# Start-up of the layer-0 norm: load and spread of the conditioning vector, and the sum of squares of x

A Trainium2 kernel in Tile, reviewed for correctness before it was run.

## The reference

~~~python
import jax, jax.numpy as jnp
from jax import lax
import numpy as np
D_MODEL = 1024
BATCH = 1
SEQ = 512
DEPTH = 2
HEAD_DIM = 64
EPS = 1e-6
LRU_WIDTH = D_MODEL // 2
LRU_BLOCKS = 8
LRU_BLOCK = LRU_WIDTH // LRU_BLOCKS
LRU_CONV = 4
LRU_C = 8.0
SB_HEADS = 8
SB_WIDTH = SB_HEADS * HEAD_DIM
Q_BLOCK = 128
N_EVEN_SPLITS = 5
SWA_HEADS = D_MODEL // HEAD_DIM
SWA_KV_HEADS = 4
SWA_GROUP = SWA_HEADS // SWA_KV_HEADS
WINDOW = 128
D_FF = 2816
FFN_CONV = 3
N_EVEN = (DEPTH + 1) // 2
N_ODD = DEPTH // 2
kernel_name = "hybrid_rglru_stickbreak_swasink_convffn"
def rms_norm(x, g):
    xf = x.astype(jnp.float32)
    y = xf * lax.rsqrt(jnp.mean(xf * xf, axis=-1, keepdims=True) + EPS)
    return (y * g.astype(jnp.float32)).astype(x.dtype)
def causal_dwconv(x, w, b):
    k_width, ch = w.shape
    y = lax.conv_general_dilated(
        x, w[:, None, :].astype(x.dtype), window_strides=(1,),
        padding=[(k_width - 1, 0)], dimension_numbers=("NWC", "WIO", "NWC"),
        feature_group_count=ch)
    return y + b.astype(x.dtype)
def adaln_params(c, w, b):
    m = jax.nn.silu(c) @ w + b
    return [t[:, None, :] for t in jnp.split(m, 6, axis=-1)]
def rg_lru(x, wa, ba, wx, bx, lam):
    bsz, seq, width = x.shape
    xb = x.reshape(bsz, seq, LRU_BLOCKS, LRU_BLOCK)
    r = jax.nn.sigmoid((jnp.einsum("bsnk,nkj->bsnj", xb, wa).reshape(bsz, seq, width) + ba).astype(jnp.float32))
    i = jax.nn.sigmoid((jnp.einsum("bsnk,nkj->bsnj", xb, wx).reshape(bsz, seq, width) + bx).astype(jnp.float32))
    log_a = -LRU_C * r * jax.nn.softplus(-lam.astype(jnp.float32))
    a = jnp.exp(log_a)
    u = jnp.sqrt(-jnp.expm1(2.0 * log_a)) * (i * x.astype(jnp.float32))
    def combine(e1, e2):
        a1, b1 = e1
        a2, b2 = e2
        return a1 * a2, a2 * b1 + b2
    _, h = lax.associative_scan(combine, (a, u), axis=1)
    return h.astype(x.dtype)
def stick_breaking(q, k, v):
    bsz, seq, heads, dh = q.shape
    nb = seq // Q_BLOCK
    scale = 1.0 / np.sqrt(dh)
    qb = q.reshape(bsz, nb, Q_BLOCK, heads, dh).transpose(1, 0, 3, 2, 4)
    kh = k.transpose(0, 2, 1, 3)
    vh = v.transpose(0, 2, 1, 3)
    kpos = jnp.arange(seq)
    def block(args):
        qi, blk = args
        z = jnp.einsum("bhqd,bhkd->bhqk", qi, kh).astype(jnp.float32) * scale
        qpos = blk * Q_BLOCK + jnp.arange(Q_BLOCK)
        mask = kpos[None, :] < qpos[:, None]
        sp = jnp.where(mask, jax.nn.softplus(z), 0.0)
        rev = lax.cumsum(sp, axis=3, reverse=True)
        w = jnp.exp(jnp.where(mask, z - rev, -jnp.inf))
        return jnp.einsum("bhqk,bhkd->bhqd", w.astype(v.dtype), vh)
    out = lax.map(block, (qb, jnp.arange(nb)))
    return out.transpose(1, 0, 3, 2, 4).reshape(bsz, seq, heads * dh)
def swa_sinks(q, k, v, sinks):
    bsz, seq, _, dh = q.shape
    nb = seq // WINDOW
    scale = 1.0 / np.sqrt(dh)
    qb = q.reshape(bsz, nb, WINDOW, SWA_KV_HEADS, SWA_GROUP, dh)
    def banded(t):
        tb = t.reshape(bsz, nb, WINDOW, SWA_KV_HEADS, dh)
        prev = jnp.concatenate([jnp.zeros_like(tb[:, :1]), tb[:, :-1]], axis=1)
        return jnp.concatenate([prev, tb], axis=2)
    kk, vv = banded(k), banded(v)
    s = jnp.einsum("bnqkgd,bnjkd->bnkgqj", qb, kk).astype(jnp.float32) * scale
    i = jnp.arange(WINDOW)[:, None]
    j = jnp.arange(2 * WINDOW)[None, :]
    band = (j > i) & (j <= i + WINDOW)
    blk = jnp.arange(nb)[:, None, None]
    mask = band[None] & ((j >= WINDOW)[None] | (blk > 0))
    s = jnp.where(mask[None, :, None, None], s, -jnp.inf)
    sink = sinks.astype(jnp.float32).reshape(SWA_KV_HEADS, SWA_GROUP)[None, None, :, :, None, None]
    m = jnp.maximum(jnp.max(s, axis=-1, keepdims=True), sink)
    p = jnp.exp(s - m)
    p = p / (jnp.sum(p, axis=-1, keepdims=True) + jnp.exp(sink - m))
    out = jnp.einsum("bnkgqj,bnjkd->bnqkgd", p.astype(v.dtype), vv)
    return out.reshape(bsz, seq, SWA_HEADS * dh)
def conv_ffn(h, w_gate, w_up, conv_w, conv_b, w_down):
    a = causal_dwconv(h @ w_gate, conv_w, conv_b)
    return (jax.nn.silu(a) * (h @ w_up)) @ w_down
def setup_inputs(seed: int = 0) -> dict:
    key = jax.random.key(seed)
    ks = iter(jax.random.split(key, 40))
    def nrm(shape, scale):
        return jax.random.normal(next(ks), shape, jnp.float32) * scale
    d = D_MODEL
    u = jax.random.uniform(next(ks), (N_EVEN, LRU_WIDTH), jnp.float32, minval=0.9, maxval=0.999)
    a0 = u ** (1.0 / LRU_C)
    lam = jnp.log(a0) - jnp.log1p(-a0)
    return {
        "x": nrm((BATCH, SEQ, d), 1.0),
        "c": nrm((BATCH, d), 1.0),
        "ada_w": nrm((DEPTH, d, 6 * d), 0.5 * d ** -0.5),
        "ada_b": nrm((DEPTH, 6 * d), 0.02),
        "norm_mix_g": 1.0 + nrm((DEPTH, d), 0.02),
        "norm_ffn_g": 1.0 + nrm((DEPTH, d), 0.02),
        "ev_w_in": nrm((N_EVEN, d, N_EVEN_SPLITS * LRU_WIDTH), d ** -0.5),
        "ev_conv_w": nrm((N_EVEN, LRU_CONV, LRU_WIDTH), LRU_CONV ** -0.5),
        "ev_conv_b": nrm((N_EVEN, LRU_WIDTH), 0.02),
        "ev_wa": nrm((N_EVEN, LRU_BLOCKS, LRU_BLOCK, LRU_BLOCK), LRU_BLOCK ** -0.5),
        "ev_ba": nrm((N_EVEN, LRU_WIDTH), 0.02),
        "ev_wx": nrm((N_EVEN, LRU_BLOCKS, LRU_BLOCK, LRU_BLOCK), LRU_BLOCK ** -0.5),
        "ev_bx": nrm((N_EVEN, LRU_WIDTH), 0.02),
        "ev_lam": lam,
        "ev_qn_g": 1.0 + nrm((N_EVEN, HEAD_DIM), 0.02),
        "ev_kn_g": 1.0 + nrm((N_EVEN, HEAD_DIM), 0.02),
        "ev_w_out": nrm((N_EVEN, LRU_WIDTH + SB_WIDTH, d), (LRU_WIDTH + SB_WIDTH) ** -0.5),
        "od_w_in": nrm((N_ODD, d, (SWA_HEADS + 2 * SWA_KV_HEADS) * HEAD_DIM), d ** -0.5),
        "od_qn_g": 1.0 + nrm((N_ODD, HEAD_DIM), 0.02),
        "od_kn_g": 1.0 + nrm((N_ODD, HEAD_DIM), 0.02),
        "od_sinks": nrm((N_ODD, SWA_HEADS), 1.0),
        "od_w_out": nrm((N_ODD, SWA_HEADS * HEAD_DIM, d), (SWA_HEADS * HEAD_DIM) ** -0.5),
        "ffn_w_gate": nrm((DEPTH, d, D_FF), d ** -0.5),
        "ffn_w_up": nrm((DEPTH, d, D_FF), d ** -0.5),
        "ffn_conv_w": nrm((DEPTH, FFN_CONV, D_FF), FFN_CONV ** -0.5),
        "ffn_conv_b": nrm((DEPTH, D_FF), 0.02),
        "ffn_w_down": nrm((DEPTH, D_FF, d), D_FF ** -0.5),
    }
def reference(x, c, ada_w, ada_b, norm_mix_g, norm_ffn_g,
              ev_w_in, ev_conv_w, ev_conv_b, ev_wa, ev_ba, ev_wx, ev_bx, ev_lam,
              ev_qn_g, ev_kn_g, ev_w_out,
              od_w_in, od_qn_g, od_kn_g, od_sinks, od_w_out,
              ffn_w_gate, ffn_w_up, ffn_conv_w, ffn_conv_b, ffn_w_down):
    bsz, seq, _ = x.shape
    for layer in range(DEPTH):
        sh1, sc1, g1, sh2, sc2, g2 = adaln_params(c, ada_w[layer], ada_b[layer])
        h = rms_norm(x, norm_mix_g[layer]) * (1.0 + sc1) + sh1
        if layer % 2 == 0:
            e = layer // 2
            xr, gr, q, k, v = jnp.split(h @ ev_w_in[e], N_EVEN_SPLITS, axis=-1)
            xr = causal_dwconv(xr, ev_conv_w[e], ev_conv_b[e])
            hr = rg_lru(xr, ev_wa[e], ev_ba[e], ev_wx[e], ev_bx[e], ev_lam[e])
            ya = hr * jax.nn.gelu(gr)
            q = rms_norm(q.reshape(bsz, seq, SB_HEADS, HEAD_DIM), ev_qn_g[e])
            k = rms_norm(k.reshape(bsz, seq, SB_HEADS, HEAD_DIM), ev_kn_g[e])
            v = v.reshape(bsz, seq, SB_HEADS, HEAD_DIM)
            yb = stick_breaking(q, k, v)
            mix = jnp.concatenate([ya, yb], axis=-1) @ ev_w_out[e]
        else:
            o = layer // 2
            p = h @ od_w_in[o]
            q_w = SWA_HEADS * HEAD_DIM
            kv_w = SWA_KV_HEADS * HEAD_DIM
            q = rms_norm(p[..., :q_w].reshape(bsz, seq, SWA_HEADS, HEAD_DIM), od_qn_g[o])
            k = rms_norm(p[..., q_w:q_w + kv_w].reshape(bsz, seq, SWA_KV_HEADS, HEAD_DIM), od_kn_g[o])
            v = p[..., q_w + kv_w:].reshape(bsz, seq, SWA_KV_HEADS, HEAD_DIM)
            mix = swa_sinks(q, k, v, od_sinks[o]) @ od_w_out[o]
        x = x + g1 * mix
        h = rms_norm(x, norm_ffn_g[layer]) * (1.0 + sc2) + sh2
        x = x + g2 * conv_ffn(h, ffn_w_gate[layer], ffn_w_up[layer], ffn_conv_w[layer],
                              ffn_conv_b[layer], ffn_w_down[layer])
    return x
_drawn_inputs = setup_inputs
def setup_inputs(seed=0):
    import zlib
    import numpy as np
    out = dict(_drawn_inputs(seed))
    spreads = {}
    factors = {'norm_mix_g': 8.0,
     'norm_ffn_g': 6.561,
     'ev_conv_b': 3.915,
     'ev_ba': 8.0,
     'ev_bx': 8.0,
     'ev_qn_g': 8.0,
     'ev_kn_g': 8.0,
     'od_qn_g': 8.0,
     'od_kn_g': 8.0,
     'od_sinks': 64.0,
     'ffn_conv_b': 8.0}
    for name, (base, spread) in spreads.items():
        noise = np.random.default_rng([zlib.crc32(name.encode()), seed]).standard_normal(out[name].shape)
        drawn = base * np.exp(spread * noise) if base else spread * noise
        out[name] = __import__('jax').numpy.asarray(drawn.astype(out[name].dtype))
    for name, factor in factors.items():
        out[name] = (out[name] * factor).astype(out[name].dtype)
    return out
~~~

## The kernel before

This version passed the check below.

Parts that the change does not touch are left out, as marked.

~~~python
from contextlib import ExitStack
import numpy as np
import concourse.bass as bass
import concourse.tile as tile
from concourse import mybir
from concourse._compat import with_exitstack
F32 = mybir.dt.float32
F32R = mybir.dt.float32r
BF16 = mybir.dt.bfloat16
AF = mybir.ActivationFunctionType
ALU = mybir.AluOpType
P = 128
S = 512
D = 1024
KC = D // P
NB = S // P
DFF = 2816
NFF = DFF // P
PLAIN = (NFF, 4)
PAIRS = [tuple(range(n, NFF, 2)) for n in PLAIN]
NWS = [4 * len(p) + 3 for p in PAIRS]
DOWN_AT = ((9, 17), (10, 18))
EPS = 1e-6
NEG = -1.0e30
_COLS = {}
_n = 0
for _name, _w in (
    ("ada_b0", 48), ("nmg0", 8), ("pad", 8), ("ada_b1", 48), ("nmg1", 8), ("nfg0", 8), ("nfg1", 8),
    ("lam", 4), ("cw", 16), ("cb", 4), ("ba", 4), ("bx", 4),
    ("qg0", 1), ("kg0", 1), ("qg1", 1), ("kg1", 1),
    ("fw0", 66), ("fw1", 66), ("fb0", 22), ("fb1", 22), ("sinks", 16),
# ... lines 32 to 34 left out
NCOLS = _n
UNITS = {}
# ... lines 37 to 45 left out
NUNITS = _u
L0_OUT_STEPS = (5, 6, 8, 9)
L1_Q_STEPS = (1, 3, 5, 7)
L1_OUT_STEPS = (11, 13, 15, 17)
ADA_STEPS = (0, 1, 2, 1, 1)
FULL = slice(0, S)
HALVES = (slice(0, S // 2), slice(S // 2, S))
@with_exitstack
def trunk(ctx, tc, xT, cvec, cols, adaw, wu, ws, w6, gate, cst, cstb, outT):
    nc = tc.nc
    V, A, PE = nc.vector, nc.scalar, nc.tensor
    const = ctx.enter_context(tc.tile_pool(name="const", bufs=1))
    wpool = ctx.enter_context(tc.tile_pool(name="wpool", bufs=4))
    work = ctx.enter_context(tc.tile_pool(name="work", bufs=2))
    pmm = ctx.enter_context(tc.tile_pool(name="pmm", bufs=4, space=bass.MemoryType.PSUM))
    paux = ctx.enter_context(tc.tile_pool(name="paux", bufs=8 - 4, space=bass.MemoryType.PSUM))
    def mm_bank(name):
        return pmm.tile([P, 512], F32, tag="mm", name=name)
    def aux_bank(name):
        return paux.tile([P, 512], F32, tag="aux", name=name)
    def bank(sel, name):
        return aux_bank(name) if sel else mm_bank(name)
    def raw_tile(name):
        return wpool.tile([P, 1024], F32, tag="raw", name=name, bufs=3)
    def pin(i):
        return tc.keep_in_program_order(i)
    c_s = const.tile([P, D], F32, name="c_s")
    col = const.tile([P, NCOLS], F32, name="col")
    x = const.tile([P, KC, S], F32, name="x")
    hpool = ctx.enter_context(tc.tile_pool(name="hpool", bufs=1))
    def h_tiles(name):
        return [hpool.tile([P, KC, S], F32R, tag=f"h{i}", name=f"{name}_{i}") for i in range(2)]
    hh, hl = h_tiles("h0")
    cs = const.tile([P, 128 + 256 + 66], F32, name="cs")
    csb = const.tile([P, 256], BF16, name="csb")
    ident = cs[:, 0:128]
    eblk = cs[:, 128:194]
    mask1 = cs[:, 194:450]
    identb = csb[:, 0:128]
    maskb = csb[:, 128:256]
    ones = const.tile([P, P], F32, name="ones")
    zero = const.tile([P, 1], F32, name="zero")
    epst = const.tile([P, 1], F32, name="epst")
    gg = const.tile([P, 2], F32, name="gg")
    s8 = const.tile([P, 8], F32, name="s8")
    nsink = const.tile([P, 16], F32, name="nsink")
    dummy = const.tile([P, 1], F32, name="dummy")
    nsh = const.tile([P, KC], F32, name="nsh")
    nc.sync.dma_start(c_s, cvec.to_broadcast([P, D]))
    V.memset(ones, 1.0 / D)
    V.memset(zero, 0.0)
    V.memset(epst, EPS)
    def head_sums(st, s, c, i=0, first=True, last=True):
        PE.matmul(st[32 * c:32 * c + 32], eblk[:, 32 - i:64 - i], s, start=first, stop=last,
                  tile_position=(0, 32 * c))
    def head_columns(dst, st, nc_, name):
        n = 32 * nc_
        msb = work.tile([P, S], F32, tag="sd", name=f"msb_{name}", bufs=1)
        V.tensor_copy(msb[:n], st[:n])
        tq = aux_bank(f"tq_{name}")
        for t in range(NB):
            PE.transpose(tq[:, t * P:t * P + n], msb[:n, t * P:(t + 1) * P], ident[:n, :n])
        tv = tq.rearrange("p (t c i) -> p t c i", t=NB, c=4)[:, :, :nc_, :dst.shape[3]]
        A.activation(dst, tv, AF.Sqrt, bias=epst)
        V.reciprocal(dst, dst)
    def head_spread(b, d, c):
        e = work.tile([P, NB, P], F32, tag="sq", name=f"e_{c}")
        ev = e.rearrange("p t (i k) -> p t i k", i=2)
        src = d[:, :, c, 0:2].unsqueeze(3).to_broadcast([P, NB, 2, 64])
        A.activation(ev, src, AF.Copy)
        for t in range(NB):
            PE.matmul(b[:, t * P:(t + 1) * P], e[:, t], ident, start=True, stop=True)
    def C(name, i=0, w=1):
        o, n = _COLS[name]
        assert i + w <= n
        return col[:, o + i:o + i + w]
    def fetch(i):
        raw = raw_tile(f"raw_{i}")
        nc.sync.dma_start(raw, wu[i])
        return raw
    def prep(i, raw=None, pin=lambda i: i, into=None):
        raw = raw or fetch(i)
        if into is None:
            into = [wpool.tile([P, 1024], F32R, tag=t, name=f"{t}_{i}") for t in ("whi", "wlo")]
        hi, lo = into
        pin(A.activation(hi, raw, AF.Copy))
        pin(V.tensor_tensor(out=lo, in0=raw, in1=hi.bitcast(F32), op=ALU.subtract))
        return hi, lo
    pending = unit_order(0)
    ready = {}
    spare = {}
    def prep_spare(keys, tiles):
        for i, key in enumerate(keys):
            pending.remove(key)
# ... lines 140 to 161 left out
    def mm3(out, whi, wlo, rhi, rlo, first, last):
        PE.matmul(out, whi, rhi, start=first, stop=False)
        PE.matmul(out, whi, rlo, start=False, stop=False)
        return PE.matmul(out, wlo, rhi, start=False, stop=last)
    ada = const.tile([P, 2, 48], F32, name="ada")
    gs = const.tile([P, 4, KC], F32, name="gs")
    ada_q = [(l, s, m) for l in range(2) for s in (1, 0, 2, 4, 3, 5) for m in range(8)][16:]
    def ada_load(l, s, m):
        t = wpool.tile([P, 1024], F32, tag="adaw", name=f"adaw_{l}_{s}_{m}", bufs=2)
        nc.sync.dma_start(t, adaw[l, s * 8 + m])
        return t
    def ada_col(l, s, m, t):
        return V.tensor_tensor_reduce(
            out=t, in0=t, in1=c_s, scale=1.0, scalar=C(f"ada_b{l}", s * 8 + m),
            op0=ALU.mult, op1=ALU.add, accum_out=ada[:, l, s * 8 + m:s * 8 + m + 1])
    def ada_step(n=1):
        for _ in range(n):
# ... lines 179 to 186 left out
    def ada_ap(l, s, m, w=1):
        return ada[:, l, s * 8 + m:s * 8 + m + w]
    def make_gs(l, ffn, m=0, w=KC):
        g = C(("nfg" if ffn else "nmg") + str(l), m, w)
        V.scalar_tensor_tensor(
            out=gs[:, 2 * l + ffn, m:m + w], in0=ada_ap(l, 4 if ffn else 1, m, w), scalar=1.0,
            in1=g, op0=ALU.add, op1=ALU.mult)
    class Norm:
        def __init__(self, l, ffn):
            self.l, self.ffn, self.tag = l, ffn, f"{l}_{ffn}"
            self.acc = work.tile([P, S], F32, tag="acc", name=f"acc_{self.tag}", bufs=1)
            self.r = None
            self.place = None
        def square(self, m, sl, pin=lambda i: i):
            if m == 0:
                A.activation(self.acc[:, sl], x[:, 0, sl], AF.Square)
                return
            s = work.tile([P, S], F32, tag="sq", name=f"sq_{self.tag}_{m}_{sl.start}")
            pin(A.activation(s[:, sl], x[:, m, sl], AF.Square))
            V.tensor_tensor(out=self.acc[:, sl], in0=self.acc[:, sl], in1=s[:, sl], op=ALU.add)
        def rstd(self, sl, parts=None, pin=lambda i: i, b=None):
            parts = parts or [self.acc[:, sl]]
            self.b = b or aux_bank(f"ms_{self.tag}_{sl.start}")
            n = 2 * len(parts)
            for i, a_ in enumerate(parts):
                for j in range(2):
                    k = 2 * i + j
                    pin(PE.matmul(self.b[:, j:j + 1], a_[:, j * P:(j + 1) * P], ones[:, 0:1], start=k == 0, stop=k == n - 1))
            self.d = work.tile([P, 2], F32, tag="sd2", name=f"sd_{self.tag}_{sl.start}")
            pin(A.activation(self.d, self.b[:, 0:2], AF.Sqrt, bias=epst))
            pin(V.reciprocal(self.d, self.d))
        def spread(self, pin=lambda i: i):
            for j in range(2):
                pin(PE.matmul(self.b[:, 256 + j * P:256 + (j + 1) * P], self.d[:, j:j + 1].to_broadcast([P, P]), ident,
                              start=True, stop=True))
            return self.b[:, 256:512]
        def keep(self, b, sl, pin=lambda i: i):
            if self.r is None:
                self.r = work.tile([P, S], F32, tag="rstd", name=f"rstd_{self.tag}", bufs=1)
            pin(A.activation(self.r[:, sl], b, AF.Copy))
        def chunk(self, m, sl, r=None, pin=lambda i: i, between=lambda: None, then=lambda w: None):
            l, ffn = self.l, self.ffn
            if self.place is None:
                t = work.tile([P, S], F32, tag="ht", name=f"ht_{self.tag}_{m}_{sl.start}")[:, sl]
# ... lines 231 to 238 left out
            pin(V.scalar_tensor_tensor(out=hl[:, m, sl], in0=t, scalar=sh, in1=hh[:, m, sl].bitcast(F32),
                                       op0=ALU.add, op1=ALU.subtract))
            return w
        def half(self, sl, pin=lambda i: i):
            with tc.high_priority():
                b = self.spread(pin)
                for m in range(KC):
                    self.chunk(m, sl, b)
        def start(self, sl, pin=lambda i: i):
            with tc.high_priority():
                self.rstd(sl, None, pin)
    def preload(func):
        pin(A.activation(dummy, epst, func))
    def proj(bank, w, sl=FULL):
        for k in range(KC):
            ws = slice(k * P, (k + 1) * P)
            mm3(bank[:, sl], w[0][:, ws], w[1][:, ws], hh[:, k, sl], hl[:, k, sl], k == 0, k == KC - 1)
    def add_x(bank, l, s, m, sl):
        V.scalar_tensor_tensor(out=x[:, m, sl], in0=bank[:, sl], scalar=ada_ap(l, s, m), in1=x[:, m, sl],
                               op0=ALU.mult, op1=ALU.add)
    keep = ctx.enter_context(tc.tile_pool(name="keep", bufs=1))
    def kept(name, shape, dtype=F32R):
        return [keep.tile(shape, dtype, tag=f"y{i}", name=f"{name}_{i}") for i in range(2)]
    lay0 = ExitStack()
    pers = lay0.enter_context(tc.tile_pool(name="l0", bufs=1))
    q2 = [pers.tile([P, 4, S], F32R, name=f"q0_{i}") for i in range(2)]
    k2 = [pers.tile([P, 4, S], F32R, name=f"k0_{i}") for i in range(2)]
    kl = [pers.tile([P, 4, S], F32R, name=f"kl0_{i}") for i in range(2)]
    xcs = pers.tile([P, 2, 2, S], F32R, tag="v", name="xcs")
    rkq = pers.tile([P, NB, 4, 4], F32, name="rkq")
    nrq = pers.tile([P, NB, 4, 4], F32, name="nrq")
    first_w = kept("first_w", [P, 2, D], F32)
    first = {}
    def load_first(s, m):
        t = first_w[s][:, m % 2]
        nc.sync.dma_start(t, adaw[0, s * 8 + m])
        first[s, m] = t
    def first_col(s, m):
        return pin(ada_col(0, s, m, first[s, m]))
    qk_raw = {}
    def fetch_qk(m):
        load_first(1, m)
        load_first(0, m)
        qk_raw[m] = fetch(pending.pop(0))
    nc.gpsimd.dma_start(col[:, :64], cols[:, :64])
    nc.gpsimd.dma_start(cs[:, 0:128], cst[:, 0:128])
    for m in range(0, KC, 2):
        nc.sync.dma_start(x[:, m:m + 2], xT[:, m:m + 2])
    fetch_qk(0)
    fetch_qk(1)
    pin(A.activation(c_s, c_s, AF.Silu))
    preload(AF.Sqrt)
    nrm = Norm(0, 0)
    ms = aux_bank("ms0")
    warm = aux_bank("warm")
    def busy(n):
        for _ in range(n):
            pin(PE.matmul(warm[:, :P], ones, ones, start=True, stop=True))
    busy(34)
    with tc.high_priority():
        acc = None
        for m in range(0, KC, 2):
            s = wpool.tile([P, 2, S], F32, tag="whi", name=f"sq0_{m}")
            pin(A.activation(s, x[:, m:m + 2], AF.Square))
            pin(V.tensor_tensor(out=s[:, 0], in0=s[:, 0], in1=s[:, 1], op=ALU.add))
            if m in (2, 4):
                pin(V.tensor_tensor(out=s[:, 0], in0=s[:, 0], in1=acc, op=ALU.add))
            acc = s[:, 0]
            if m >= 4:
                for j in range(NB):
                    pin(PE.matmul(ms[:, j:j + 1], acc[:, j * P:(j + 1) * P], ones[:, 0:1], start=m + j == 4,
                                  stop=m + j == KC - 2 + NB - 1))
                busy(m // 2 - 2)
        sd = work.tile([P, NB], F32, tag="sd2", name="sd0")
        pin(A.activation(sd, ms[:, 0:NB], AF.Sqrt, bias=epst))
        first_col(1, 0)
        make_gs(0, 0, 0, 1)
        pin(V.reciprocal(sd, sd))
        first_col(0, 0)
        rb = aux_bank("rb0")
        for j in range(NB):
            pin(PE.matmul(rb[:, j * P:(j + 1) * P], sd[:, j:j + 1].to_broadcast([P, P]), ident, start=True, stop=True))
        busy(2)
        def first_weights():
            raw = qk_raw.pop(0)
            whi, wlo = (wpool.tile([P, 1024], F32R, tag=n, name=f"{n}_0") for n in ("whi", "wlo"))
            pin(V.tensor_copy(whi, raw))
            return whi, wlo, raw
        whi, wlo, raw = nrm.chunk(0, FULL, rb, pin, first_weights, lambda w:
                                  pin(V.tensor_tensor(out=w[1], in0=w[2], in1=w[0].bitcast(F32), op=ALU.subtract)))
        nrm.keep(rb, FULL, pin)
    def rg_tile(name):
        return pers.tile([P, S], F32, tag="rg", name=name, bufs=8)
    banks = [bank(b >= 4, f"qk{b}") for b in range(8)]
    def qk(m, w):
        for b in range(8):
            ws = slice(b * P, (b + 1) * P)
            mm3(banks[b], w[0][:, ws], w[1][:, ws], hh[:, m], hl[:, m], False, m == KC - 1)
    for a_, b_ in ((whi, hh), (wlo, hh), (whi, hl)):
        for b in range(8):
            PE.matmul(banks[b], a_[:, b * P:(b + 1) * P], b_[:, 0], start=a_ is whi and b_ is hh, stop=False)
    fetch_qk(2)
    for m in range(1, KC):
        first_col(1, m)
        make_gs(0, 0, m, 1)
        first_col(0, m)
        w = nrm.chunk(m, FULL, None, pin, lambda: prep(unit("l0_qk", m), qk_raw.pop(m), pin))
        if m == 1:
            nc.sync.dma_start(col[:, 64:], cols[:, 64:])
            nc.sync.dma_start(cs[:, 128:], cst[:, 128:])
            nc.sync.dma_start(csb, cstb)
        if m + 2 < KC:
            fetch_qk(m + 2)
        if m == 4:
            sp = softplus_exp(nc, const, C("lam", 0, 4))
            preload(AF.Sqrt)
        qk(m, w)
    prefetch(2)
    kraw = [rg_tile(f"kraw{c}") for c in range(4)]
    qlo = keep.tile([P, 4, S], F32R, tag="y0", name="qlo")
    st, done = None, []
    for pair in ((0, 1), (4, 5), (2, 3), (6, 7)):
        s = {}
        for b in pair:
            c = b % 4
            s[b] = work.tile([P, S], F32, tag="ht" if b < 4 else "sq", name=f"sqk_{b}", bufs=2)
            A.activation(s[b], banks[b], AF.Square)
            if b < 4:
# ... lines 367 to 382 left out
    for c in range(4):
        b = aux_bank(f"rk{c}")
        head_spread(b, rkq, c)
        kn = work.tile([P, S], F32, tag="ht", name=f"kn_{c}")
# ... lines 387 to 394 left out
    for pair in ((0, 1), (2, 3)):
        r, ig, a, xc, bg, ge = {}, {}, {}, {}, {}, {}
        for c in pair:
            bx = mm_bank(f"xr{c}")
            proj(bx, take(unit("l0_xr", c)))
            ada_step(ADA_STEPS[1])
            xc[c] = rg_tile(f"xc{c}")
            A.activation(xc[c], bx, AF.Identity, bias=C("cb", c), scale=C("cw", 12 + c))
            for s in (1, 2, 3):
                V.scalar_tensor_tensor(out=xc[c][:, s:], in0=bx[:, :S - s], scalar=C("cw", (3 - s) * 4 + c),
                                       in1=xc[c][:, s:], op0=ALU.mult, op1=ALU.add)
        for c in pair:
            xh, xl = (xcs[:, c % 2, i] for i in range(2))
            split(xh, xl, xc[c])
            graw = raw_tile(f"graw{c}")
            nc.sync.dma_start(graw[:, :256], gate[c])
            gw = work.tile([P, 2, 256], F32R, tag="sq", name=f"gw{c}")
            gwh, gwl = gw[:, 0], gw[:, 1]
            split(gwh, gwl, graw[:, :256])
            pr, pi = aux_bank(f"pr{c}"), aux_bank(f"pi{c}")
            for q, pb in ((0, pr), (1, pi)):
                mm3(pb, gwh[:, q * P:(q + 1) * P], gwl[:, q * P:(q + 1) * P], xh, xl, True, True)
            r[c] = rg_tile(f"r{c}")
            ig[c] = rg_tile(f"ig{c}")
# ... lines 419 to 421 left out
        for c in pair:
            bg[c] = mm_bank(f"gr{c}")
            proj(bg[c], take(unit("l0_gr", c)))
            ada_step(ADA_STEPS[2])
        for c in pair:
            a[c] = rg_tile(f"a{c}")
            pin(A.activation(a[c], r[c], AF.Exp, scale=s8[:, 4 + c:5 + c]))
            pin(A.activation(r[c], r[c], AF.Tanh, scale=s8[:, c:c + 1]))
        for c in pair:
            a2 = rg_tile(f"a2{c}")
            A.activation(a2, a[c], AF.Square)
            V.scalar_tensor_tensor(out=r[c], in0=a2, scalar=1.0, in1=r[c], op0=ALU.add, op1=ALU.mult)
        for c in pair:
            ge[c] = rg_tile(f"ge{c}")
            pin(A.activation(ge[c], bg[c], AF.Gelu_apprx_tanh))
        for c in pair:
            pin(A.activation(r[c], r[c], AF.Sqrt))
            V.tensor_tensor(out=ig[c], in0=ig[c], in1=r[c], op=ALU.mult)
            V.tensor_tensor_scan(out=a[c], data0=a[c], data1=ig[c], initial=0.0, op0=ALU.mult, op1=ALU.add)
            V.tensor_tensor(out=ge[c], in0=a[c], in1=ge[c], op=ALU.mult)
            split(yh[:, c], yl[:, c], ge[c])
    vb = [mm_bank(f"v{t}") for t in range(NB)]
    for u in range(4):
        w = take(unit("l0_v", u))
        for kk in range(2):
            k = 2 * u + kk
            sl = slice(kk * 512, (kk + 1) * 512)
            for t in range(NB):
                ts = slice(t * P, (t + 1) * P)
                mm3(vb[t], hh[:, k, ts], hl[:, k, ts], w[0][:, sl], w[1][:, sl], k == 0, k == KC - 1)
        ada_step(ADA_STEPS[3])
    wts = [hpool.tile([P, KC * S], F32, tag=f"h{i}", name=f"wt_{i}") for i in range(2)]
    slots = [wts[0][:, o:o + 1280] for o in (0, 1280, 2560)] + [wts[1][:, 2048 + o:2048 + o + 1280] for o in (0,)]
    vp = wts[1][:, 0:2048].rearrange("p (t n) -> p t n", t=NB)
    v = pers.tile([P, NB, 512], F32, tag="v", name="v0")
    V.memset(vp[0:1, 0], 0.0)
    for t in range(NB):
        A.activation(v[:, t], vb[t], AF.Copy)
    nc.sync.dma_start(vp[1:113], v[0:112])
    nc.sync.dma_start(vp[113:P], v[112:P - 1])
    nc.sync.dma_start(vp[0:1, 1:NB], v[P - 1:P, 0:NB - 1])
    def v_steps():
        for t in range(NB):
            V.tensor_tensor(out=v[:, t], in0=v[:, t], in1=vp[:, t], op=ALU.subtract)
    toff = (0, 512, 1024, 896)
    state = {}
    def att_z(h):
        c = h // 2
        wt = [rg_tile(f"w{h}_{i}") for i in range(3)]
        w = [wt[0][:, 0:128], wt[0][:, 128:384], wt[1][:, 0:384], wt[2]]
        for i in range(NB):
            n = P * (i + 1)
            qs = slice(i * P, (i + 1) * P)
            z = mm_bank(f"z{h}_{i}")
            PE.matmul(z[:, :n], q2[h % 2][:, c, qs], k2[h % 2][:, c, :n], start=True, stop=False)
            PE.matmul(z[:, :n], q2[h % 2][:, c, qs], kl[h % 2][:, c, :n], start=False, stop=False)
            PE.matmul(z[:, n - P:n], identb, maskb, start=False, stop=True)
            sm = rg_tile(f"sm{h}_{i}")
            A.activation(sm[:, :n], z[:, :n], AF.Sigmoid, scale=nrq[:, i, c, 2 + h % 2:3 + h % 2])
            A.activation(w[i], z[:, :n], AF.Sigmoid, scale=rkq[:, i, c, 2 + h % 2:3 + h % 2])
            V.tensor_tensor_scan(out=w[i][:, ::-1], data0=sm[:, 0:n][:, ::-1], data1=w[i][:, ::-1],
                                 initial=0.0, op0=ALU.mult, op1=ALU.add)
        state["w", h] = w
    def att_t(h):
        w = state.pop(("w", h))
        wt = slots[h % 4]
        for ji, js in enumerate(((0,), (1, 3), (2,))):
            tb = mm_bank(f"wt{h}_{js[0]}")
            o = 0
            base = toff[js[0]]
            for j in js:
                for i in range(j, NB):
                    PE.transpose(tb[:, o:o + P], w[i][:, j * P:(j + 1) * P], ident)
                    o += P
            copy((1, 0, 1)[ji], wt[:, base:base + o], tb[:, :o])
        state["t", h] = wt
    def att_o(c):
        wt = [state.pop(("t", 2 * c + i)) for i in range(2)]
        av = mm_bank(f"av{c}")
        for j in range(NB):
            n = S - j * P
            ws = slice(toff[j], toff[j] + n)
            for i in range(2):
                h = 2 * c + i
                PE.matmul(av[i * 64:i * 64 + 64, j * P:S], v[:, j, h * 64:(h + 1) * 64], wt[i][:, ws],
                          start=j == 0, stop=j == NB - 1, tile_position=(0, i * 64))
        split(q2[0][:, c], q2[1][:, c], av)
    def out_m(w, l, m, srch, srcl, sl=FULL, mid=None):
# ... lines 510 to 517 left out
    def out_unit(w, l, u, srch, srcl, sl=FULL, nrm=None):
        for m in (2 * u, 2 * u + 1):
            out_m(w, l, m, srch, srcl, sl)
            if nrm is not None:
                nrm.square(m, sl)
    def tail(nrm, run, ms, before=lambda: None):
        for m in ms:
            run(m, HALVES[0])
            nrm.square(m, HALVES[0], pin)
        preload(AF.Sqrt)
        before()
        def spread(i):
            pin(i)
            nrm.half(HALVES[0], pin)
        cut = len(ms) // 2
        for m in ms[:cut]:
            last = run(m, HALVES[1])
        pin(last)
        nrm.start(HALVES[0], pin)
        for m in ms[:cut]:
            nrm.square(m, HALVES[1], pin)
        for m in ms[cut:]:
            run(m, HALVES[1], spread if m == ms[-1] else None)
            nrm.square(m, HALVES[1], pin)
    def out_tail(l, srch, srcl, tiles, place=None):
# ... lines 543 to 570 left out
    def proj2(pairs, sl):
        for k in range(KC):
            ws = slice(k * P, (k + 1) * P)
            for b, w in pairs:
                mm3(b[:, sl], w[0][:, ws], w[1][:, ws], hh[:, k, sl], hl[:, k, sl], k == 0, k == KC - 1)
    def ffn(l, nrm, nxt=None, before=None, after=None, b11=None, b21=None):
        LO, HI = HALVES
        steps = PAIRS[l]
        NST, PL = len(steps), PLAIN[l]
        with tc.tile_pool(name=f"ffn{l}", bufs=2) as pool:
            G, ah, al = nc.gpsimd, {}, {}
            def act_tiles(name, shape=(P, S), dtype=F32R):
                return [pool.tile(list(shape), dtype, tag=t, name=f"{t}{name}", bufs=8 if NST else 9) for t in ("ah", "al")]
            def finish(f, bg, bu, sign):
                t = pool.tile([P, S], F32, tag="gt", name=f"gt{l}_{f}")
                A.activation(t, bg, AF.Identity, bias=C(f"fb{l}", f), scale=C(f"fw{l}", 44 + f))
                for s in (1, 2):
                    V.scalar_tensor_tensor(out=t[:, s:], in0=bg[:, :S - s], scalar=C(f"fw{l}", (2 - s) * 22 + f),
                                           in1=t[:, s:], op0=ALU.mult, op1=ALU.add)
                A.activation(t, t, AF.Silu)
                def close():
                    V.scalar_tensor_tensor(out=t, in0=bu, scalar=sign, in1=t, op0=ALU.mult, op1=ALU.mult)
# ... lines 593 to 605 left out
            class Item:
# ... lines 607 to 617 left out
                def tile(self):
# ... lines 619 to 622 left out
                    self.t = p.tile([P, 1024], F32, tag=self.tag, name=f"r_{self.name}", bufs=bufs)
                def load(self):
                    if self.t is None and self.base is None:
                        self.tile()
                        i = nc.sync.dma_start(self.t[:, :self.width], self.src)
                        if NST:
                            pin(i)
                def sum(self):
                    self.load()
                    if self.sums:
                        return
                    self.sums = True
                    if self.plus is not None:
                        G.dma_start(self.t, self.plus, accum_op=ALU.add)
                    elif self.base is not None:
                        for b in self.base:
                            b.sum()
                        self.tile()
                        G.tensor_tensor(out=self.t, in0=self.base[0].t, in1=self.base[1].t, op=ALU.add)
                        for b in self.base:
                            b.left -= 1
                def prep(self, pin=lambda i: i):
# ... lines 645 to 649 left out
                    hi, lo = (wpool.tile([P, 1024], F32R, tag=t, name=f"{t}_{self.name}") for t in ("whi", "wlo"))
# ... lines 651 to 669 left out
            if NST:
                n1 = pair_of(pool.tile([P, 2, 4, 256], F32R, tag="n1", name=f"n1_{l}", bufs=1))
            ks = [slice(0, 4), slice(4, 8)]
            p11, p21, p22, t4 = ([h[:, ks[k], sl] for h in (hh, hl)] for k, sl in ((0, LO), (1, LO), (1, HI), (0, HI)))
            def add_to(a, b):
                for i in range(2):
                    G.dma_start(a[i], b[i], accum_op=ALU.add)
            def split_form(dst, src, neg=False):
                for i in range(2):
                    hi, lo = (d[:, 2 * i:2 * i + 2] for d in dst)
                    pin(A.activation(hi, src[i], AF.Copy, scale=-1.0 if neg else 1.0))
                    if neg:
                        pin(V.scalar_tensor_tensor(out=lo, in0=src[i], scalar=-1.0, in1=hi.bitcast(F32),
# ... lines 683 to 688 left out
            def product(i, slot):
                w, b = blocks[i][slot].w, forms[slot]
                for j in range(2):
# ... lines 692 to 694 left out
                    if slot == "E":
                        s["x"] = mm_bank(f"x{l}_{i}_{j}")
                    out = s["x"][:, HI] if slot in "CF" else s["x"][:, LO] if slot == "E" else s["y"][:, LO]
                    for k in range(4):
                        o = j * 512 + k * P
                        m = [PE.matmul(out, w[a][:, o:o + P], b[c][:, k], start=slot in "AEF" and k + a + c == 0,
                                       stop=k == 3 and a == 1, skip_group_check=True) for a, c in ((0, 0), (0, 1), (1, 0))]
                        if j + k == 0:
                            first = m[0]
# ... lines 704 to 706 left out
                    if slot == "A":
                        s["p1"] = work.tile([P, S], F32, tag="sq", name=f"p1_{l}_{i}_{j}")
                        A.activation(s["p1"][:, LO], y[:, LO], AF.Copy)
                    elif slot == "F":
                        s["p5"] = work.tile([P, S], F32, tag="ht", name=f"p5_{l}_{i}_{j}")
                        A.activation(s["p5"][:, LO], x[:, HI], AF.Copy)
                        V.tensor_tensor(out=x[:, LO], in0=x[:, LO], in1=s["p1"][:, LO], op=ALU.add)
                    elif slot == "G":
                        V.tensor_tensor(out=x[:, HI], in0=y[:, LO], in1=s["p5"][:, LO], op=ALU.add)
                    elif slot == "B":
                        V.tensor_tensor(out=y[:, HI], in0=y[:, LO], in1=s["p5"][:, LO], op=ALU.add)
                    elif slot == "C":
                        s["close"] = finish(steps[i] + j, x, y, -1.0)
                    elif slot == "D":
                        s["close"]()
            def out_x(b, m, sl):
                add_x(b, l, 5, m, sl)
                if nxt is None:
                    nc.sync.dma_start(outT[:, m, sl], x[:, m, sl])
                elif sl is FULL:
                    nxt.square(m, sl)
# ... lines 728 to 756 left out
            clock = [0.0]
            def job(it, run, us, done=True):
                if it.at is None:
                    it.at = clock[0]
# ... lines 761 to 775 left out
            def downs(gi):
                for m in range(KC):
                    job(Item(f"d{l}_{gi}_{m}", wu[UNITS[f"d{l}"] + 8 * gi + m], "raw"),
                        lambda w, m=m: down(gi, m, w), 5.5)
# ... lines 780 to 801 left out
            job(tails[2], down_rest, 5.5)
            last = [Item(f"d{l}_2_{m}", w6[l * 4 + m - 4], "raw", 768) for m in range(4, KC)]
            for m in range(4, KC if nxt is None else KC - 2):
                sls = HALVES if m == KC - 1 else (FULL,)
                job(last[m - 4], lambda w, m=m, sls=sls: down_last(m, w, sls), 4.1)
            seen = []
# ... lines 808 to 813 left out
            def loads(c):
                now, full = order[c][0].at, set()
                for it in list(to_load):
                    if it.at - it.lead > now:
                        break
                    if it.t is None and (it.tag in full or not it.room()):
                        full.add(it.tag)
                        continue
                    it.load()
# ... lines 823 to 851 left out
            if NST:
                n2, t3 = (pair_of(t) for t in kept(f"forms{l}", [P, 2, 4, 256]))
                forms = {"A": p11, "B": t3, "C": p22, "D": t4, "E": p21, "F": n1, "G": n2}
                f11, f21 = twos(b11), twos(b21)
                def shift(t, ms, sign):
                    for i, m in enumerate(ms):
                        pin(A.activation(t[i // 2][:, i % 2], t[i // 2][:, i % 2], AF.Identity,
                                         bias=ada_ap(l, 3, m) if sign > 0 else nsh[:, m:m + 1], scale=sign))
                def make_n1():
                    for a, b in zip(f11, b12):
# ... lines 862 to 864 left out
                def make_n2():
                    for a, b in zip(f11, b22):
                        pin(V.tensor_tensor(out=a, in0=a, in1=b, op=ALU.add))
                    split_form(n2, f11, True)
                    shift(b12, range(4), -1.0)
                    shift(f21, range(4, 8), -1.0)
# ... lines 871 to 899 left out
            prefetch(2)
            tail(nxt, lambda m, sl, mid=None: down_last(m, last[m - 4].w, (sl,), mid), (KC - 2, KC - 1), before)
            return after()
    nrm1 = Norm(1, 0)
# ... lines 904 to 907 left out
    def kv_start():
        kb = [mm_bank(f"k1_{c}") for c in range(2)]
        vb = [bank(t >= 2, f"v1_{t}") for t in range(NB)]
        kw = [take(unit("l1_k", c), 1, pin) for c in range(2)]
        vw = [take(unit("l1_v", u)) for u in range(2)]
        for sl in HALVES:
# ... lines 914 to 918 left out
            for t in (0, 1) if sl is HALVES[0] else (2, 3):
                ts = slice(t * P, (t + 1) * P)
                for k in range(KC):
                    w, ws = vw[k // 4], slice(k % 4 * 256, (k % 4 + 1) * 256)
                    mm3(vb[t][:, :256], hh[:, k, ts], hl[:, k, ts], w[0][:, ws], w[1][:, ws], k == 0, k == KC - 1)
        return kb, vb
    hh, hl = h_tiles("h1")
# ... lines 926 to 928 left out
    fx = ctx.enter_context(tc.tile_pool(name="fx", bufs=1))
    b11, b21 = (fx.tile([P, 4, 256], F32, name=n) for n in ("b11", "b21"))
    lay1 = ExitStack()
    pl = lay1.enter_context(tc.tile_pool(name="l1", bufs=1))
    q2 = [pl.tile([P, KC, S], F32R, name=f"q1_{i}") for i in range(2)]
    oh, ol = q2
    kh, kl = kept("k1", [P, 4, S])
    v1 = pl.tile([P, NB, 256], F32, name="v1")
    rk = pl.tile([P, NB, 2, 2], F32, name="rk1")
    nrq = [pl.tile([P, NB, 4, 2], F32, name=f"nrq1_{i}") for i in range(2)]
    kraw = pl.tile([P, 2, S], F32, tag="sc", name="kraw1", bufs=3)
    st = aux_bank("stk1")
    s = [work.tile([P, S], F32, tag="sq", name=f"sqk1_{c}", bufs=2) for c in range(2)]
# ... lines 942 to 947 left out
    V.tensor_scalar(out=nsink, in0=C("sinks", 0, 16), scalar1=-1.0, scalar2=None, op0=ALU.mult)
    for t in range(NB):
        V.tensor_copy(v1[:, t], vb[t][:, :256])
    for c in range(2):
        b = aux_bank(f"rk1_{c}")
        head_spread(b, rk, c)
        kn = work.tile([P, S], F32, tag="ht", name=f"kn1_{c}")
# ... lines 955 to 962 left out
    def swa_s(kv, n):
# ... lines 964 to 970 left out
        for g in range(4):
            q = q2[g % 2][:, 2 * kv + g // 2, qs]
            PE.matmul(sv(g), q, kh[:, kv, k0:k0 + nk], start=True, stop=False)
            PE.matmul(sv(g), q, kl[:, kv, k0:k0 + nk], start=False, stop=True)
        sc = pl.tile([P, 4, 257], F32, tag="sc", name=f"sc{kv}_{n}", bufs=3)
        m8 = pl.tile([P, 12], F32, tag="m8", name=f"m8{kv}_{n}", bufs=3)
        ks = slice(256 - nk, 256)
        nc.gpsimd.tensor_copy(sc[:, :, 256:257], nsink[:, 4 * kv:4 * kv + 4].unsqueeze(2))
        for g in range(4):
            h = 4 * kv + g
            V.tensor_tensor_reduce(
                out=sc[:, g, ks], in0=sv(g), in1=mask1[:, ks], scale=nrq[h // 8][:, n, h // 2 % 4, h % 2:h % 2 + 1],
                scalar=nsink[:, h:h + 1], op0=ALU.add, op1=ALU.min, accum_out=m8[:, g:g + 1])
        for g in range(4):
# ... lines 985 to 992 left out
    def swa_t(kv, n):
        sc = state.pop(("s", kv, n))
        nkb = 1 if n == 0 else 2
        pt = [pl.tile([P, S], F32, tag="pt", name=f"pt{kv}_{n}_{i}", bufs=8) for i in range(nkb)]
# ... lines 997 to 1017 left out
    def q_proj(c):
# ... lines 1019 to 1023 left out
        s = work.tile([P, S], F32, tag="sq", name=f"sqq1_{c}", bufs=2)
# ... lines 1025 to 1042 left out
    DT, DO = 2, 3
# ... lines 1044 to 1077 left out
def softplus_exp(nc, pool, lam):
    V, A = nc.vector, nc.scalar
    t = pool.tile([P, 5, 4], F32, name="sp_t")
# ... lines 1081 to 1086 left out
def softplus8(nc, t, out):
    V = nc.vector
# ... lines 1089 to 1100 left out
def _layout(i):
# ... lines 1102 to 1104 left out
    parts = {
# ... lines 1106 to 1108 left out
        "qg0": np.tile(f["ev_qn_g"][0], 2)[:, None], "kg0": np.tile(f["ev_kn_g"][0], 2)[:, None],
        "qg1": np.tile(f["od_qn_g"][0], 2)[:, None], "kg1": np.tile(f["od_kn_g"][0], 2)[:, None],
# ... lines 1111 to 1173 left out
def kernel(**inputs):
# ... lines 1175 to 1178 left out
    for name, a in _layout(inputs).items():
        a = np.ascontiguousarray(a)
        arrays[name] = a
        args.append(nc.dram_tensor(name, a.shape, mybir.dt.from_np(a.dtype), kind="ExternalInput").ap())
    args.append(nc.dram_tensor("outT", (P, KC, S), F32, kind="ExternalOutput").ap())
# ... lines 1184 to 1189 left out
~~~

## The change

The conditioning vector is fetched as a single 4 KiB row instead of a 128-way broadcast DMA. The tensor engine spreads it over the partitions with a one-row matmul against `ones`, and Silu with `scale=float(D)` undoes the 1/D in `ones`. The sum of squares for the first norm is accumulated in PSUM over all four pairs of chunks, instead of being partly chained on the vector engine. The filler matmuls and the Sqrt table preload are moved to suit the new timing.

~~~diff
--- before.py
+++ after.py
@@ -90,9 +90,10 @@
     s8 = const.tile([P, 8], F32, name="s8")
     nsink = const.tile([P, 16], F32, name="nsink")
     dummy = const.tile([P, 1], F32, name="dummy")
     nsh = const.tile([P, KC], F32, name="nsh")
-    nc.sync.dma_start(c_s, cvec.to_broadcast([P, D]))
+    c_row = const.tile([1, D], F32, name="c_row")
+    nc.sync.dma_start(c_row, cvec)
     V.memset(ones, 1.0 / D)
     V.memset(zero, 0.0)
     V.memset(epst, EPS)
     def head_sums(st, s, c, i=0, first=True, last=True):
@@ -285,31 +286,30 @@
     for m in range(0, KC, 2):
         nc.sync.dma_start(x[:, m:m + 2], xT[:, m:m + 2])
     fetch_qk(0)
     fetch_qk(1)
-    pin(A.activation(c_s, c_s, AF.Silu))
-    preload(AF.Sqrt)
     nrm = Norm(0, 0)
     ms = aux_bank("ms0")
     warm = aux_bank("warm")
     def busy(n):
         for _ in range(n):
             pin(PE.matmul(warm[:, :P], ones, ones, start=True, stop=True))
-    busy(34)
+    busy(8)
+    for i in range(2):
+        cb = mm_bank(f"c{i}")
+        pin(PE.matmul(cb, ones[0:1], c_row[:, i * S:(i + 1) * S], start=True, stop=True))
+        pin(A.activation(c_s[:, i * S:(i + 1) * S], cb, AF.Silu, scale=float(D)))
+    busy(12)
     with tc.high_priority():
-        acc = None
         for m in range(0, KC, 2):
             s = wpool.tile([P, 2, S], F32, tag="whi", name=f"sq0_{m}")
             pin(A.activation(s, x[:, m:m + 2], AF.Square))
             pin(V.tensor_tensor(out=s[:, 0], in0=s[:, 0], in1=s[:, 1], op=ALU.add))
-            if m in (2, 4):
-                pin(V.tensor_tensor(out=s[:, 0], in0=s[:, 0], in1=acc, op=ALU.add))
-            acc = s[:, 0]
-            if m >= 4:
-                for j in range(NB):
-                    pin(PE.matmul(ms[:, j:j + 1], acc[:, j * P:(j + 1) * P], ones[:, 0:1], start=m + j == 4,
-                                  stop=m + j == KC - 2 + NB - 1))
-                busy(m // 2 - 2)
+            for j in range(NB):
+                pin(PE.matmul(ms[:, j:j + 1], s[:, 0, j * P:(j + 1) * P], ones[:, 0:1], start=m + j == 0,
+                              stop=m + j == KC - 2 + NB - 1))
+            busy(3)
+        preload(AF.Sqrt)
         sd = work.tile([P, NB], F32, tag="sd2", name="sd0")
         pin(A.activation(sd, ms[:, 0:NB], AF.Sqrt, bias=epst))
         first_col(1, 0)
         make_gs(0, 0, 0, 1)
@@ -317,9 +317,9 @@
         first_col(0, 0)
         rb = aux_bank("rb0")
         for j in range(NB):
             pin(PE.matmul(rb[:, j * P:(j + 1) * P], sd[:, j:j + 1].to_broadcast([P, P]), ident, start=True, stop=True))
-        busy(2)
+        busy(4)
         def first_weights():
             raw = qk_raw.pop(0)
             whi, wlo = (wpool.tile([P, 1024], F32R, tag=n, name=f"{n}_0") for n in ("whi", "wlo"))
             pin(V.tensor_copy(whi, raw))
~~~

## The check

The check is the build for the chip, then a run in the instruction-level simulator with its race detector on. The run must end, and the outputs must be finite and agree with the reference within bounds. The ways it can end:

A. it passes
B. a data race: two accesses to the same memory (SBUF, PSUM or DRAM) that nothing orders, a PSUM bank conflict among them
C. a semaphore race: a wait that different increments can meet, or an increment or clear that is not ordered with a wait and can change what the wait sees
D. deadlock or hang: instructions wait on each other for ever, whether the build finds the cycle, the simulator stops, or the run times out
E. NaN or inf turns up in an output or on the way
F. wrong values: finite, but they differ from the reference by more than the check allows
G. a read of memory that was never written or still holds another tile's data, or an access out of bounds
H. the build refuses the kernel: no space, an operand or instruction that the hardware rules do not allow, or a check of the builder such as low-precision accumulation
I. the chip stops the program with an error

## The review, before the run

**Values of `c_s`.** `ones` is memset to `1.0 / D` = 2^-10. `PE.matmul(cb, ones[0:1], c_row[...])` contracts over one partition, so `cb[p, n]` = c[n]/1024 for all 128 p. The Silu scale of 1024 restores c[n], and both factors are powers of two, so nothing is rounded. The two trips write `c_s[:, 0:512]` and `c_s[:, 512:1024]`, which cover all that `ada_col` reads through `in1=c_s`. `cvec` had to have a leading 1 for `to_broadcast([P, D])`, so its shape matches the `[1, D]` tile.

**Operand rules.** The stationary operand is [1,128] and the moving operand [1,512], both starting at partition 0. The output is [128,512] F32, exactly one bank. ScalarE may read PSUM. Safe.

**PSUM slots, "mm".** There are four slots. `c0` and `c1` take two and are freed after their Silu reads. `qk0` to `qk3` come later under the same tag. Each Silu depends only on its matmul, so nothing waits backward. The two `cb` tiles lie in different banks, so Silu on `c0` may overlap the matmul into `c1`.

**PSUM slots, "aux".** `ms0`, `warm` and `rb0` use three of four, as before. No `busy` call follows `busy(4)`, so `warm` is freed before `qk4` to `qk7` need all four.

**Accumulation in `ms`.** `start=m + j == 0` holds only at m=0, j=0. `stop` needs m+j = 9, met only at m=6, j=3. The first start clears the bank's written-bits. Columns 1 to 3 at m=0 then overwrite, and m=2, 4, 6 add. That is the column scheme the old code used from m=4. `busy(3)` now falls inside the open group, but it writes the `warm` bank, so its starts cannot clear bits of `ms`.

**Sum of squares.** Each `s[:, 0]` holds the sum of two squared chunks, and four such tiles are contracted. All eight chunks count once. The removed `acc` chain has no other visible reader, and only the order of F32 additions changes.

**"whi" slots.** `sq0_0` to `sq0_6` fill the four slots. `whi_0` is the fifth tile and waits for the PE reads of `sq0_0`, which are pinned earlier. No cycle.

**Pinned order.** PE: busy(8), c0, c1, busy(12), the four `ms` groups with fillers, then rb. ACT: two Silus, four Squares, preload, Sqrt. VectorE: four adds, then `first_col`. Every edge points forward in program order. The preload writes only `dummy`, so moving it affects table timing alone.

**Uninitialised reads.** `c_row` is written whole by the DMA, `ones` by the memset, and `ms[:, 0:NB]` in all four columns.

**SBUF space, the place of least trust.** `c_row` has one partition, but the allocator reserves its 4096 bytes on every partition, for the whole kernel. Before the change the visible tiles add up per partition as follows:
- const about 25.7 kB
- hpool 32.8 kB
- wpool 53.2 kB
- work 14.4 kB
- keep 16.4 kB
- the layer-0 pool 74.2 kB

That is about 216.7 kB. Layer 1 with `fx` comes to about 216.8 kB. The change raises these to about 220.8 and 220.9 kB.

The Trainium skill's page on SBUF gives 224 KiB (229.4 kB) active per partition, and 208 KiB (213.0 kB) after the default DMA scratch. The earlier version already exceeds the second figure and built, so the scratch must be smaller here, set in lines not shown. With 8 KiB of scratch the limit is 221.2 kB and the visible tiles still fit, narrowly. With 4 KiB there is ample room.

The FFN pool of layer 1 has hidden tiles, and `bufs=8 if NST else 9` hints that its budget is tight. That peak cannot be computed from the text. A refusal for space is the main risk; no fault of ordering or value was found.

Chances: A 64%, B 2%, C 1%, D 3%, E 1%, F 3%, G 2%, H 23%, I 1%.

Forecast: A.

## The result

The version passed the check. It also gave the right result on a Trainium2 chip.

## Which parts matter

Each of these was run through the same check:

- the change without its part at lines 297 to 299 (from `busy(34)`) of the kernel before: was refused by the build ("  line 1180, in kernel: with tile.TileContext(nc) as tc:")
- the change without its part at lines 304 to 311 (from `if m in (2, 4):`) of the kernel before: passed the check

## Why

**`c_s` has a complete writer.** The change removes both the broadcast load and the in-place Silu, so the loop over `cb` is now the only printed writer of `c_s`. Its two trips write `c_s[:, i * S:(i + 1) * S]`, columns 0 to 511 and then 512 to 1023, which is all of D = 1024. `ada_col` reads the whole tile through `in1=c_s`.

The run that left out the part from `busy(34)` bears on this. It kept the load into `c_row` but lacked the loop, so no printed line wrote `c_s`. The build refused it at `with tile.TileContext(nc) as tc:`. The full message is not shown. That a tile which is read and never written caused it is an inference, though one that fits.

**The scale is right.** `ones` holds `1.0 / D`, so `PE.matmul(cb, ones[0:1], c_row[...])` over one partition leaves c/1024 on every partition. `scale=float(D)` inside Silu restores c before the function is applied. Without that factor Silu would see values near zero and every `ada` column would be wrong (not run).

**One PSUM group, opened once.** `start=m + j == 0` holds only at m = 0, j = 0. `stop=m + j == KC - 2 + NB - 1` is 9, met only at m = 6, j = 3. By the Trainium skill's page on PSUM, a start clears the written-bits of the whole bank on the quadrants it writes, and a matmul without it overwrites where the bit is clear and adds where it is set. So columns 1 to 3 overwrite at m = 0, and all four columns add at m = 2, 4 and 6.

By that page's rule, a `start=j == 0` would on a chip clear the bits on every trip and leave only the last pair's sum (not run). The fillers `busy(3)` do use `start=True`, but they write `warm`, a tile in another bank. Aimed at `ms`, they would clear the open group's bits (not run).

**The chain and the four contractions agree.** The run with the old `acc` chain in place of lines 304 to 311 also passed. Both forms sum the same eight squared chunks. The removed `acc = None` does no harm there, because `acc` is assigned at m = 0 before its first read at m = 2. In the printed diff the new `preload(AF.Sqrt)` is contiguous with this part. If it was left out too, that run had no preload here and still passed, which fits a call that writes only `dummy`.

**Slots and order.** The `mm` tag has four slots. `c0` and `c1` take two, and their Silu reads come before `qk0` to `qk3` in code order. The `aux` tag holds `ms0`, `warm` and `rb0` out of four. The `whi` tag has four slots: the four `sq0` tiles fill them, and `whi_0` waits for the pinned PE reads of `sq0_0`, which stand earlier in the code. The waits traced in the printed lines all point forward in code order.

**Space.** `c_row` costs 4096 bytes on every partition although it fills one row. The build accepted it. How much room is left, and the peak inside the layer-1 FFN, the evidence does not settle. No run shown gives times, so whether the start-up became faster is open as well.

## On a chip

The kernel also gave the right result on a Trainium2 chip, so correctness is settled for that run. The simulator pass alone would have left open whether the chip's written-bits behave as modelled over the `ms` group; the skill's PSUM page describes the rule the code relies on. Nothing shown measures the gain from the one-row load or the moved fillers.

## The review in hindsight

The review was right. The step that decided it was "Accumulation in `ms`": it counted m + j, found a single start and a single stop, and saw that "it writes the `warm` bank, so its starts cannot clear bits of `ms`". The count for `c_s`, two trips covering columns 0 to 1023, was equally important. The run without the loop was refused.

Two points were weaker. "Both factors are powers of two, so nothing is rounded" takes for granted how the tensor engine carries F32 operands. The runs show only agreement within bounds. A refusal by the build, with space as the main fear, got 23 per cent on a count of the visible tiles of about 220.8 and 220.9 kB. Its inference that the earlier version already exceeded the default budget and built was a fair way to limit that fear; the build accepted the kernel, though the size of the scratch is still not shown.

## What to carry to other kernels

When a load is replaced by a computed spread, check that the new writer covers every column that later code reads, and that any constant folded into the operand, here 1/D, is undone before a nonlinear function. When an accumulation group is widened over more trips, evaluate the start and stop conditions for every trip, and check that matmuls with `start=True` placed between its members write another bank or other quadrants of the bank. Count a one-row tile at its full per-partition size on all partitions.
